# A change to a kernel

A Trainium2 kernel in Tile. Each change is traced through the code before it is run; then its result is given, and at the end why.

## The inputs

From the reference program:

~~~python
D_MODEL = 1024
BATCH = 1
SEQ = 1024
DEPTH = 1
MEM_LEN = 256
NORM_EPS = 1e-6
HALF_STEP = 0.5
D_FF = 2816
RWKV_HEADS = 8
RWKV_HEAD_DIM = 64
RWKV_WIDTH = RWKV_HEADS * RWKV_HEAD_DIM
DECAY_LORA = 64
AAA_LORA = 64
GATE_LORA = 128
RWKV_GN_EPS = 64e-5
RWKV_SIZES = (RWKV_WIDTH, RWKV_WIDTH, RWKV_WIDTH, DECAY_LORA, AAA_LORA, GATE_LORA)
RWKV_COLS = 3 * RWKV_WIDTH + DECAY_LORA + AAA_LORA + GATE_LORA
SWA_Q_HEADS = 8
SWA_KV_HEADS = 2
SWA_GROUP = SWA_Q_HEADS // SWA_KV_HEADS
SWA_HEAD_DIM = 64
SWA_SIZES = (SWA_Q_HEADS * SWA_HEAD_DIM, SWA_KV_HEADS * SWA_HEAD_DIM, SWA_KV_HEADS * SWA_HEAD_DIM)
SWA_COLS = SWA_Q_HEADS * SWA_HEAD_DIM + 2 * SWA_KV_HEADS * SWA_HEAD_DIM
WINDOW = 128
BLOCK = 128
ROPE_THETA = 500000.0
ROPE_DIM = SWA_HEAD_DIM // 4
MEM_HEADS = 4
MEM_HEAD_DIM = 128
MEM_WIDTH = MEM_HEADS * MEM_HEAD_DIM
N_BRANCH = 3
BRANCH_WIDTH = 512
IN_SIZES = (RWKV_COLS, SWA_COLS, MEM_WIDTH, N_BRANCH * D_MODEL)
NEG_INF = -1e30
~~~

The reference program's inputs, by name, type and shape:

~~~text
x: float32 [1, 1024, 1024]
mem: float32 [1, 256, 1024]
positions: int32 [1, 1024]
ffn1_pre_g: float32 [1, 1024]
ffn1_w_in: float32 [1, 1024, 5632]
ffn1_w_out: float32 [1, 2816, 1024]
ffn1_post_g: float32 [1, 1024]
mix_pre_g: float32 [1, 1024]
w_in: float32 [1, 1024, 6144]
gate_b: float32 [1, 3072]
rwkv_mu: float32 [1, 1792]
rwkv_w0: float32 [1, 512]
rwkv_w_up: float32 [1, 64, 512]
rwkv_a0: float32 [1, 512]
rwkv_a_up: float32 [1, 64, 512]
rwkv_g_up: float32 [1, 128, 512]
rwkv_k_k: float32 [1, 512]
rwkv_k_a: float32 [1, 512]
rwkv_r_k: float32 [1, 8, 64]
rwkv_gn_g: float32 [1, 512]
rwkv_gn_b: float32 [1, 512]
swa_sinks: float32 [1, 8]
mem_norm_g: float32 [1, 1024]
mem_w_kv: float32 [1, 1024, 1024]
w_branch: float32 [1, 3, 512, 1024]
w_out: float32 [1, 1024, 1024]
mix_post_g: float32 [1, 1024]
ffn2_pre_g: float32 [1, 1024]
ffn2_w_in: float32 [1, 1024, 5632]
ffn2_w_out: float32 [1, 2816, 1024]
ffn2_post_g: float32 [1, 1024]
~~~

## The kernel

This version passes the check below. Parts that the changes do not touch are left out, as marked.

~~~python
import contextlib
import numpy as np
import concourse.bacc as bacc
import concourse.bass as bass
import concourse.tile as tile
from concourse import mybir
from concourse.bass_utils import run_bass_kernel_spmd
F32 = mybir.dt.float32
F32R = mybir.dt.float32r
I32 = mybir.dt.int32
ALU = mybir.AluOpType
ACT = mybir.ActivationFunctionType
AXX = mybir.AxisListType.X
P = 128
T = 1024
TH = 512
D = 1024
KD = D // P
DFF = 2816
KF = DFF // P
MEM = 256
EPS = 1e-6
KP = KF // 2
OUT_FORMS = (("b11", 0), ("b21", 1), ("t2", "s2"), ("t3", "s3"), ("t4", 3), ("t1", "s1"), ("b22", "s4"))
B_FORM = {b: i for i, (b, _) in enumerate(OUT_FORMS)}
SUMS = ("s1", "s2", "s3", "s4")
LAST_FORM = len(OUT_FORMS) - 1
FIRST = {"ffn1": 9, "ffn2": 13}
PINS = {"ffn1": (78,), "ffn2": (42, 114), "outs": (12,), "mixer": (27, 132), "projection": (21,)}
MIX_FIRST = (12, 13, 8, 4)
FILL = (18, 19, 14, 15)
HALVES = ((0, 0, TH), (1, 0, TH))
TAIL = ((1, 0, TH // 2), (1, TH // 2, TH))
NPAIR = 4
MAIN_PSUM = ("po", "px", "py", "pr", "pgate", "pq", "pb", "pw")
OPS = 8
KEEP = KP - OPS
RAWS = 5
SCRATCH = 1024
FORM_TILES = {"ffn1": 8, "ffn2": 12}
# ... lines 41 to 49 stand in the diff
C = 64
NC_ = T // C
DECAY = float(np.exp(-0.5))
GN_EPS = 64e-5
THETA = 500000.0
def _two_pi_parts():
    rest, parts = 2.0 * np.pi, []
    for _ in range(2):
        parts.append(float(np.ldexp(np.floor(np.ldexp(rest, 8 + 11 * len(parts))), -8 - 11 * len(parts))))
        rest -= parts[-1]
    return parts + [float(np.float32(rest))]
# ... lines 61 to 81 left out
class WindowBlock(Block):
# ... lines 83 to 91 left out
    def scores(self):
        nc, V, S, k = self.nc, self.nc.vector, self.nc.scalar, self.k
        before = P if self.b else 0
# ... lines 95 to 97 left out
        for kv in (0, 1):
            for q in (0, 1):
                ps = k.psum("sc")
                rows = slice(q * 64, q * 64 + 64)
                for j in (0, 1):
                    last = self.mm(ps[:, j * n : (j + 1) * n], self.qs[rows, kv * 2 + j], self.kd[kv][rows, kcols])
# ... lines 104 to 119 left out
        V, S, tc, sc, st = self.nc.vector, self.nc.scalar, self.k.tc, self.sc, self.st
# ... lines 121 to 130 left out
    def turn(self):
        self.pt = self.pool.tile([P, 2, 8, P], F32, tag="pt", name="pt", bufs=2)
        for i in (0, 4):
            ps = self.k.psum("ptr")
            for j in range(4):
                last = self.turned(ps[:, j * P : (j + 1) * P], self.sc[:, i + j])
# ... lines 137 to 142 left out
    def values(self):
        ps = self.k.psum("pv")
        parts = (self.vt[:, self.b - 1], self.vd[:, self.b - 1]) if self.b else (self.vt[:, 0],)
# ... lines 146 to 152 left out
class MemoryBlock(Block):
# ... lines 154 to 158 left out
    def scores(self):
        V, S = self.nc.vector, self.nc.scalar
        scale = float(128 ** -0.5)
        banks = []
        st = self.pool.tile([P, 3, 4], F32, tag="mst", name="mst", bufs=2)
        for a in (0, 1):
            ps = self.k.psum("msc")
            for j in (0, 1):
                last = self.mm(ps[:, j * MEM : (j + 1) * MEM], self.qm[:, 2 * a + j], self.km[:, 2 * a + j])
# ... lines 168 to 171 left out
        for i in range(4):
            S.activation(self.pr[:, i], banks[i // 2][:, (i % 2) * MEM : (i % 2 + 1) * MEM], ACT.Exp, scale=scale,
                         bias=st[:, 1, i : i + 1], accum_out=st[:, 2, i : i + 1])
# ... lines 175 to 177 left out
        return last
    def turn(self):
        self.pt = self.pool.tile([P, 4, 2, P], F32, tag="pt", name="mpt", bufs=2)
        for a in (0, 1):
            ps = self.k.psum("mptr")
            for j in (0, 1):
                for kt in (0, 1):
                    last = self.turned(ps[:, (j * 2 + kt) * P : (j * 2 + kt + 1) * P], self.pr[:, 2 * a + j, kt * P : (kt + 1) * P])
            self.copied = [self.nc.scalar.copy(self.pt[:, 2 * a : 2 * a + 2], ps.rearrange("p (j k c) -> p j k c", j=2, k=2))]
        return last
    def values(self):
        ps = self.k.psum("mpv")
        for h in range(4):
            for kt in (0, 1):
                self.mm(ps[:, h * P : (h + 1) * P], self.vm[:, kt, h * P : (h + 1) * P], self.pt[:, h, kt, :], start=kt == 0, stop=kt == 1)
        self.k.y_out(ps, self.y_d, self.b, self.pool)
# ... lines 194 to 200 stand in the diff
    def gate_order(n):
        return [(0, 0)] + [i for j in range(1, n) for i in ((j, 0), (j - 1, 1))] + [(n - 1, 1)]
    def plan(self):
        io, seq = self.io, []
        for f in ("ffn1", "ffn2"):
            items = [(f + "_gate", i) for i in self.gate_order(FIRST[f])] + [(f + "_rest", j) for j in range(FIRST[f])]
            items += [(f + "_pair", j) for j in range(FIRST[f], KF)]
            items += [(f + "_out", (n, q)) for n in range(len(OUT_FORMS)) for q in range(KP)]
            if f == "ffn1":
                seq += items
# ... lines 211 to 218 stand in the diff
                seq += items
        self.seq = seq
        self.held = None
        self.raws = []
        for name, i in seq:
            f, _, kind = name.partition("_")
# ... lines 225 to 227 left out
            if kind == "gate":
                self.raws.append(io[f + "_in"][i[0]][:, i[1] * KH : (i[1] + 1) * KH])
                continue
            strips = [(f + "_in", i), (f + "_in", i + KF)] if kind else [(name, i)]
            self.raws += [io[n][j][:, a : a + KH] for n, j in strips for a in (0, KH)]
        self.raw_pos, self.raw_ready = 0, []
        self.lead, self.urgent = 300, 1000
# ... lines 235 to 246 left out
        bufs = KEEP if pool else OPS
        pool = pool or self.wpool
        hi = pool.tile([P, 4, P], F32R, tag="w_hi", name="w_hi", bufs=bufs)
        self.nc.scalar.copy(hi, x)
        lo = pool.tile([P, 4, P], F32R, tag="w_lo", name="w_lo", bufs=bufs)
        self.split_last = self.nc.vector.tensor_tensor(lo, x, hi.bitcast(F32), ALU.subtract)
        return hi, lo
    def operands(self):
        V = self.nc.vector
        odd = False
        for name, i in self.seq:
            kind = name.partition("_")[2]
            odd = not odd and kind == "gate"
            a1 = self.raw(RAWS - 1 - (kind == "gate" and not odd))
            if kind == "out":
                kept = name == "ffn2_out" and i[0] == LAST_FORM and i[1] < KEEP
# ... lines 263 to 267 left out
            a2 = self.raw(RAWS - 2)
# ... lines 269 to 271 left out
            if kind in ("rest", "pair"):
                b1, b2 = self.raw(RAWS - 3), self.raw(RAWS - 4)
# ... lines 274 to 287 left out
        with self.tc.high_priority(offset=self.lead if lead is None else lead):
# ... lines 289 to 294 left out
    def take(self, name, i, hold=False):
        if not hold:
            self.op_base = self.op_use
        self.prefetch()
        key, op = self.ops_ready.pop(0)
        assert key == (name, i), (key, name, i)
        self.op_use += 1
        return op
# ... lines 303 to 308 left out
    def vec(self, name, j=0):
        o, n = VOFF[name]
        return self.vecs[:, o + j : o + j + 1]
# ... lines 312 to 318 left out
        for i, _ in enumerate(self.project_steps(w, u, outs)):
# ... lines 320 to 326 left out
    def product(self, ps, w, x, first=False, last=False):
        for k in range(KH):
            self.mm3(ps, tuple(t[:, k] for t in w), x[k], first and k == 0, last and k == KH - 1, skip_group_check=True)
    def psum(self, name="mm"):
        tag = "mm" if name in MAIN_PSUM else "bg"
        return self.pmm.tile([P, TH], F32, tag=tag, name=name, bufs=4)
    def rstd(self, sqs, width, pool, n, between):
        nc = self.nc
        V = nc.vector
        keep = self.tc.keep_in_program_order
        nb = n // P
        ps = self.psum("ps_ms")
# ... lines 339 to 341 left out
        m, y, hm, q = (pool.tile([P, 4], F32, tag="rs" + t, name="rs" + t, bufs=2)[:, :nb] for t in "myhq")
        with self.tc.high_priority(offset=self.lead):
# ... lines 344 to 353 left out
        with self.tc.high_priority(offset=self.lead):
# ... lines 355 to 357 left out
    def last_root(self, sqs, pool):
        nc = self.nc
        V, S = nc.vector, nc.scalar
        keep = self.tc.keep_in_program_order
        nb = sqs[0].shape[1] // P
        ps, out = self.psum("ps_ms"), self.psum("ps_rs")
# ... lines 364 to 368 left out
        with self.tc.high_priority(offset=self.lead):
# ... lines 370 to 378 left out
    def inverse_root(self, sq, pool, between=None):
        nc = self.nc
        n = sq.shape[1]
        hi, lo, y = (pool.tile([P, n], t, tag=f"sq{n}", name=name, bufs=4) for t, name in ((F32R, "sq_hi"), (F32R, "sq_lo"), (F32, "rs")))
        ps = self.psum("ps_rs")[:, :n]
        V, S = nc.vector, nc.scalar
        keep = self.tc.keep_in_program_order
        with self.tc.high_priority(offset=self.lead):
# ... lines 387 to 392 left out
        with self.tc.high_priority(offset=self.lead):
# ... lines 394 to 406 left out
    def split(self, x, hi, lo):
        self.nc.scalar.copy(hi, x)
        self.nc.vector.tensor_tensor(lo, x, hi.bitcast(F32), ALU.subtract)
    def sum_squares(self, xs, pool):
        nc = self.nc
        n = xs[0].shape[1]
        acc = None
        for x in xs:
            sq = pool.tile([P, n], F32, tag=f"sq{n}", name="sq", bufs=4)
            nc.scalar.activation(sq, x, ACT.Square)
            if acc is None:
                acc = sq
            else:
                nc.vector.tensor_tensor(acc, acc, sq, ALU.add)
        return acc
    def pre_norm(self, x, part, gname, u, pool):
        h, lo, hi = part
        xs = [t[h][:, lo:hi] for t in x]
        rs = self.inverse_root(self.sum_squares(xs, pool), pool)
# ... lines 426 to 434 stand in the diff
        out = self.new_u()
        for h in (0, 1):
            for k in range(KD):
                out[k][h] = self.qpool.tile([P, TH], F32, tag="acc", name="acc", bufs=16)
        return out
    def project_first(self, u, h, raws):
        for raw, f in zip(raws, MIX_FIRST):
            w, o = self.strip("win", f), self.psum("pr")
            yield from self.project_steps(w, u, {h: o})
            self.nc.scalar.copy(raw[:, 8 + h * TH : 8 + (h + 1) * TH], o)
    def factors_norm(self, xs, part, gname, pool, between=None, then=None):
        h, lo, hi = part
        xs = [x[h][:, lo:hi] for x in xs]
        rs = self.inverse_root(self.sum_squares(xs, pool), pool, between)
        for k in range(KD) if then else (0, 4, 1, 5, 2, 6, 3, 7):
            self.nc.vector.scalar_tensor_tensor(xs[k], xs[k], self.vec(gname, k), rs, ALU.mult, ALU.mult)
# ... lines 451 to 453 left out
        self.fs = {"b11": [], "b21": []}
# ... lines 455 to 463 left out
    def factors_begin(self, pool):
        fs = self.fs
        for n in ("t2", "b22", "t1"):
            fs[n] = [(self.u_tile(), self.u_tile()) for _ in range(KH)]
        self.t2, self.t3 = ([pool.tile([P, TH], F32, tag="t", name="t", bufs=8) for _ in range(KH)] for _ in (0, 1))
    def quarters(self, xs):
        return ([xs[k + a][h] for k in range(KH)] for h in (0, 1) for a in (0, KH))
    def factors_part(self, xs, part, pool):
        V = self.nc.vector
        fs, t2, t3 = self.fs, self.t2, self.t3
        x11, x21, x12, x22 = self.quarters(xs)
# ... lines 475 to 479 left out
        for k in range(KH):
            t1 = pool.tile([P, TH], F32, tag="up" if k < 2 else "m1", name="t1", bufs=2)
            V.tensor_tensor(*cut(t1, x12[k], x11[k]), ALU.subtract)
            self.split(*cut(t1, *fs["t1"][k]))
    def factors_end(self, xs):
        V = self.nc.vector
        fs = self.fs
        x11, x21, x12, x22 = self.quarters(xs)
# ... lines 488 to 492 left out
        for x, n in ((self.t3, "t3"), (x22, "b22"), (self.t2, "t4")):
            for k in range(KH):
                self.split(x[k], *fs[n][k])
    def ffn_in(self, f, x, form_d, first_d, parts, norm):
        nc, V = self.nc, self.nc.vector
        with self.tc.tile_pool(reuse_waits="tile", name="ffn_in", bufs=2) as pool:
# ... lines 499 to 501 left out
            for part in parts:
# ... lines 503 to 506 left out
            for _ in gates:
                pass
            self.log_table, self.up = False, None
            pairs = []
# ... lines 511 to 518 stand in the diff
        nc, fs, sums = self.nc, self.fs, {}
        for j, part in self.gate_order(FIRST[f]):
            if not part:
                sums[j] = self.psum("px")
            w, x = self.take(f + "_gate", (j, part)), fs["b21" if part else "b11"]
            for k in range(KH):
                self.mm3(sums[j], tuple(t[:, k] for t in w), x[k], not part and k == 0, part > 0 and k == KH - 1, skip_group_check=True)
                yield 3
            tag, bufs = ("gate", 6) if part else ("px", 3)
            t = pool.tile([P, TH], F32, tag=tag, name="first", bufs=bufs)
            with self.tc.high_priority(offset=self.urgent):
                nc.scalar.copy(t, sums[j])
            nc.sync.dma_start(first_d[j, part], t)
    def pinned(self):
        n = self.pins.pop(0) if self.pins else None
        if n is None:
            return contextlib.nullcontext()
        while self.gone < n:
            self.gone += next(self.ahead)
        return self.tc.issue_after(self.last_mm.ins)
# ... lines 539 to 550 stand in the diff
        nc, V = self.nc, self.nc.vector
        a11, a12, a21, a22 = a
        with self.tc.issue_after(behind.ins):
            V.tensor_tensor(a22, a21, a22, ALU.add)
# ... lines 555 to 562 stand in the diff
            self.sums_loads("ffn2", q, a)
            yield
            self.sums_made("ffn2", q, a, self.split_last)
    def unit(self):
        if self.units:
            next(self.units, None)
    def out_forms(self, i, first, second, pool, form_d):
        nc, V = self.nc, self.nc.vector
        (b11, b12), (b21, b22) = first, second
        t2, t3, t4 = (pool.tile([P, TH], F32, tag="t", name=n, bufs=8) for n in ("h2", "h3", "h4"))
        V.tensor_tensor(t3, b22, b12, ALU.subtract)
        V.tensor_tensor(t2, t3, b11, ALU.add)
        V.tensor_tensor(b12, b12, b11, ALU.subtract)
        V.tensor_tensor(t4, b21, t2, ALU.subtract)
        for n, t in (("b11", b11), ("b21", b21), ("t2", t2), ("t3", t3), ("t4", t4), ("t1", b12), ("b22", b22)):
            nc.sync.dma_start(form_d[B_FORM[n], i], t)
    def ffn_in_gate(self, name, j, pool):
        nc, fs = self.nc, self.fs
        px, py = self.psum("px"), self.psum("py")
        self.product(px, self.take(name, j), fs["b11"], True)
        x = pool.tile([P, TH], F32, tag="px", name="m1", bufs=3)
        with self.tc.high_priority(offset=self.urgent):
            nc.scalar.copy(x, px)
        self.product(py, self.take(name, j), fs["b21"], True, True)
        g = pool.tile([P, TH], F32, tag="gate", name="g", bufs=6)
        with self.tc.high_priority(offset=self.urgent):
# ... lines 589 to 591 left out
    def ffn_in_pair(self, f, j, pool, first_d):
        nc, fs = self.nc, self.fs
        V = nc.vector
        ahead = j < FIRST[f]
        name = f + ("_rest" if ahead else "_pair")
        if ahead:
            px = self.psum("px")
            m1 = pool.tile([P, TH], F32, tag="m1", name="m1", bufs=2)
            g0 = pool.tile([P, TH], F32, tag="gate", name="g", bufs=6)
            nc.sync.dma_start(m1, first_d[j, 0])
            nc.sync.dma_start(g0, first_d[j, 1])
        else:
            px, _, g0 = self.ffn_in_gate(name, j, pool)
        def out(ps, what):
            t = pool.tile([P, TH], F32, tag="px", name=what, bufs=3)
            with self.tc.high_priority(offset=self.lead):
                if ahead:
                    V.tensor_tensor(t, ps, m1, ALU.add)
                else:
                    nc.scalar.copy(t, ps)
            return t
        pz = self.psum("pz")
# ... lines 614 to 618 left out
        up = pool.tile([P, TH], F32, tag="up", name="up", bufs=2)
        with self.tc.high_priority(offset=self.lead):
            self.up = V.tensor_tensor(up, px, z, ALU.add)
        self.product(pz, self.take(name, j), fs["b22"], last=True)
        g1 = pool.tile([P, TH], F32, tag="gate", name="g", bufs=6)
# ... lines 624 to 639 left out
        return self.forms.tile([P, TH], F32R, tag="form", name="form", bufs=self.form_extra)
# ... lines 641 to 654 left out
        kept = {}
# ... lines 656 to 674 left out
        self.ffn_out(f, LAST_FORM, nxt, acc, part=TAIL[0], kept=kept)
# ... lines 676 to 683 left out
        for _ in self.ffn_out_steps(*args, **kw):
            pass
    def ffn_out_steps(self, f, n, hid, acc, first=0, end=KH, part=(0, 0, TH), kept=None):
        _, lo, hi = part
# ... lines 688 to 702 left out
        add = lambda out, x: self.nc.vector.tensor_tensor(out, ps, x, ALU.add)
# ... lines 704 to 724 left out
        h, lo, hi = part
# ... lines 726 to 733 left out
    def post_norm(self, acc, part, gcol, xr, pool, save=None):
        nc = self.nc
        h, lo, hi = part
        cols = slice(h * TH + lo, h * TH + hi)
        xs = [acc[k][h][:, lo:hi] for k in range(KD)]
        end = save is self.io["out"]
        last = end and cols.stop == T
        with self.tc.high_priority(offset=self.urgent if end else 0):
# ... lines 742 to 745 left out
        rs = self.last_root(sqs, pool) if last else self.inverse_root(sq, pool, self.between)
# ... lines 747 to 755 left out
        nc, io = self.nc, self.io
        V = nc.vector
# ... lines 758 to 785 left out
        self.half_gb = cp.tile([P, 24], F32, name="half_gb")
# ... lines 787 to 802 left out
        before = cp.tile([P, P], F32, name="is_before")
        nc.gpsimd.memset(before, 1.0)
        nc.gpsimd.affine_select(before, before, [[1, P]], ALU.is_gt, 0.0, base=0, channel_multiplier=-1)
# ... lines 806 to 818 left out
        cur, before = (self.chunked(raw[:, i : i + T], out) for i in (8, 7))
# ... lines 820 to 826 left out
        bufs = 1 if tag == "rawl" else len(MIX_FIRST) - 1
        return self.rawpool.tile([P, T + 8], F32R, tag=tag, name=name, bufs=bufs)[:, :T]
    def halves_split(self, name, x, lo):
        hi = self.raw_part("raw", name + "_hi")
# ... lines 831 to 847 left out
    def rwkv_prep(self, u, pool, pk_d, ab_d, bonus_d, att_d):
        nc = self.nc
        V, S = nc.vector, nc.scalar
        keep = self.tc.keep_in_program_order
        t4 = lambda n: pool.tile([P, T], F32, tag="t4", name=n)
# ... lines 853 to 863 left out
        S.activation(self.sg, gd, ACT.Tanh, scale=0.5)
# ... lines 865 to 867 left out
        t4r = lambda n: pool.tile([P, T], F32R, tag="t4", name=n)
# ... lines 869 to 891 left out
        for p in range(NPAIR):
# ... lines 893 to 952 left out
            else:
                within = {3: lambda: made.append(decays(p + 1))} if p + 1 < NPAIR else {}
# ... lines 955 to 957 left out
        for i, f in enumerate(ATT_BLOCKS[:ATT_FIRST]):
            self.att_block(f, u, att_d, lambda: t4("att"), later["k"] if i == ATT_FIRST - 1 else {})
    def rwkv_invert(self, pool, ab_d, inv_d):
        nc = self.nc
        V = nc.vector
        x = pool.tile([P, C, C], F32, name="inv", bufs=1)
        nc.sync.dma_start(x, ab_d.rearrange("c p q s t -> (c p q) s t"))
        for j in range(1, C - 1):
            n = C - 1 - j
            tmp = pool.tile([P, C * C // 4], F32, tag="itmp", name="itmp", bufs=1)
            t = tmp[:, : j * n].rearrange("p (a b) -> p a b", b=n)
            V.tensor_tensor(t, x[:, j : j + 1, j + 1 :].broadcast_to([P, j, n]), x[:, 0:j, j : j + 1].broadcast_to([P, j, n]), ALU.mult)
# ... lines 970 to 976 stand in the diff
        ROWS = (lo, hi)
        W4 = NPAIR * C
        v3 = lambda ps, a=0: ps[:, a : a + W4].rearrange("p (n t) -> p n t", t=C)
        at = lambda ps, p, q, a=0: ps[ROWS[q], a + p * C : a + (p + 1) * C]
        pairs = [(p, q) for p in range(NPAIR) for q in (0, 1)]
# ... lines 982 to 985 left out
        def load(c):
            n = {"f": tile("f", [NPAIR, 5, C], 3), "d": tile("dinv", [NPAIR, C])}
            nc.sync.dma_start(n["f"], pk_d[c])
            for q in (0, 1):
                nc.sync.dma_start(n["d"][ROWS[q]], inv_d[c, :, q].rearrange("p s t -> s p t"))
            n["gz"] = tile("gz", [2, NPAIR, 2, C])
            for t in ("uv", "sv"):
                n[t] = tile(t, [2, NPAIR, C])
# ... lines 994 to 1008 left out
        def masked(n, a):
            for q in (0, 1):
                rows = slice(0, P) if a else ROWS[1 - q]
                V.tensor_tensor(n["gz"][rows, q, :, a, :], n["grams"][q].rearrange("p (n a t) -> p n a t", a=2, t=C)[rows, :, a, :],
                                self.gmask[rows, a : a + 1, :].broadcast_to([rows.stop - rows.start, NPAIR, C]), ALU.mult)
        def turned(n):
            ps = self.psum("bkt")
            for p in range(NPAIR):
                keep(nc.tensor.transpose(ps[:, p * P : (p + 1) * P], both(n["f"][:, p, 0:2, :]), self.ident))
            S.copy(n["bk"], ps.rearrange("p (n q t) -> p n q t", q=2, t=C))
        def out(c, n):
            ps = self.psum("y")
            for p, q in pairs:
                mm(at(ps, p, q), n["uv"][:, q, p, :], n["gz"][:, q, p, 1, :], start=p == 0, stop=False, skip_group_check=True)
            for p, q in pairs:
                self.behind = mm(at(ps, p, q), n["sv"][ROWS[q], q, p, :], n["f"][ROWS[q], p, 3, :], start=False, stop=p == NPAIR - 1, skip_group_check=True)
# ... lines 1025 to 1030 stand in the diff
        grams(n)
        masked(n, 1)
        turned(n)
        before = None
        for c in range(NC_):
            last = c == NC_ - 1
            nxt = None if last else load(c + 1)
            wc = self.wc[:, c, :].rearrange("p n -> p n ()")
            ps = self.psum("z")
# ... lines 1040 to 1042 left out
            z = tile("z", [NPAIR, C])
            V.tensor_copy(z, v3(ps))
            sw = tile("sw", [NPAIR, C])
            for q in (0, 1):
                G.tensor_tensor(sw[ROWS[q]], n["sv"][ROWS[q], q], wc[ROWS[q]].broadcast_to([64, NPAIR, C]), ALU.mult)
            py = out(c - 1, before) if c else self.psum("y")
# ... lines 1049 to 1052 left out
            if not last:
                values(nxt, py)
# ... lines 1055 to 1057 left out
                    mm(at(ps, p, q), n["bk"][:, p, q, :], n["uv"][:, q, p, :])
                t = tile("ts", [NPAIR, C])
                V.tensor_tensor(t, v3(ps), wc.broadcast_to([P, NPAIR, C]), ALU.mult)
                for q in (0, 1):
                    V.tensor_tensor(nxt["sv"][ROWS[q], q], t[ROWS[q]], sw[ROWS[q]], ALU.add)
# ... lines 1063 to 1069 stand in the diff
        keep = self.tc.keep_in_program_order
        rs = pool.tile([P, NPAIR, T], F32, name="yrs", bufs=1)
        fin = lambda name: pool.tile([P, TH], F32, tag="fin", name=name, bufs=3)
        halves = [(p, slice(h * TH, (h + 1) * TH)) for p in range(NPAIR) for h in (0, 1)]
        squares = []
        flat = lambda n: pool.tile([P, NPAIR, 5, C], F32R, tag="f", name=n, bufs=3).rearrange("p n a t -> p (n a t)")
        sg, up = tuple(flat("sg_" + n)[:, :T] for n in ("hi", "lo")), flat("g_up")
        up = up[:, : NPAIR * P], up[:, NPAIR * P : 2 * NPAIR * P]
        def square(i):
            if i < len(halves):
                p, cols = halves[i]
                sq, hi, lo = (pool.tile([P, TH], t, tag=name, name=name, bufs=2) for t, name in ((F32, "ysq"), (F32R, "ysq_hi"), (F32R, "ysq_lo")))
                nc.gpsimd.tensor_tensor(sq, y[:, p, cols], y[:, p, cols], ALU.mult)
                keep(S.activation(hi, y[:, p, cols], ACT.Square))
                V.tensor_tensor(lo, sq, hi.bitcast(F32), ALU.subtract)
# ... lines 1085 to 1097 left out
        for p in range(NPAIR):
            keep(S.activation(rs[:, p], rs[:, p], ACT.Exp, scale=-0.5))
        for h in (0, 1):
            self.split(self.sg[:, h * TH : (h + 1) * TH], *(x[:, h * TH : (h + 1) * TH] for x in sg))
        self.split(self.g_up, *up)
# ... lines 1103 to 1105 left out
        for i, (p, cols) in enumerate(halves):
            bo = fin("bo_in")
            nc.sync.dma_start(bo, bonus_d[p][:, cols])
            r = rs[:, p, cols]
            V.scalar_tensor_tensor(r, y[:, p, cols], self.vec("rwkv_gn_g", p), r, ALU.mult, ALU.mult)
            V.scalar_tensor_tensor(r, r, self.vec("rwkv_gn_b", p), bo, ALU.add, ALU.add)
            pg = self.psum("gup")
            for n, (w, x) in enumerate(((0, 0), (0, 1), (1, 0))):
                end = keep(nc.tensor.matmul(pg, up[w][:, p * P : (p + 1) * P], sg[x][:, cols], start=n == 0, stop=n == 2))
            V.scalar_tensor_tensor(r, pg, 0.25, r, ALU.mult, ALU.mult)
# ... lines 1116 to 1121 stand in the diff
        self.gate_out(g, ps, pool, gate_d)
    def gate_out(self, g, ps, pool, gate_d):
        if self.held is not None:
            self.held.append(lambda: self.gate_out(g, ps, pool, gate_d))
            return
        t = pool.tile([P, T], F32, tag="gate", name="gate", bufs=2)
        for h in (0, 1):
            self.nc.scalar.activation(t[:, h * TH : (h + 1) * TH], ps[h], ACT.Tanh, scale=0.5, bias=self.half_gb[:, g : g + 1])
        self.nc.sync.dma_start(gate_d[g], t)
    def filling(self, u, pool, gate_d, y_d):
        for g in range(GATES_EARLY, 22):
            ps = {h: self.psum("pgate") for h in (0, 1)}
            yield from self.project_steps(self.strip("win", 24 + g), u, ps)
            self.gate_out(g, ps, pool, gate_d)
# ... lines 1136 to 1139 left out
        ws = [self.strip("win", 24 + g, n > 0) for n, g in enumerate(gs)]
        ps = [{h: self.psum("pgate") for h in (0, 1)} for _ in gs]
# ... lines 1142 to 1157 left out
    def start(self, x, pool, km_d, vm_d):
        nc, tc, io = self.nc, self.tc, self.io
        V = nc.vector
# ... lines 1161 to 1165 left out
        strips = []
# ... lines 1167 to 1189 left out
        def keys(h, ks=range(KD)):
# ... lines 1191 to 1219 left out
        ps = col = None
        self.fs = {"b11": [], "b21": []}
# ... lines 1222 to 1233 left out
        rs = pool.tile([P, MEM], F32, name="mem_rs", bufs=1)
# ... lines 1235 to 1246 left out
        nc, io = self.nc, self.io
        V = nc.vector
# ... lines 1249 to 1261 left out
        nc.scalar.activation(cos, n, ACT.Sin, scale=-1.0, bias=self.half_pi)
        V.tensor_scalar(sin, sin, self.rope_c[:, 1:2], None, ALU.mult)
    def rotate(self, x, sw, cos, sin):
        V = self.nc.vector
# ... lines 1266 to 1272 left out
    def att_block(self, f, u, att_d, tile, within={}):
        for i, _ in enumerate(self.att_steps(f, u, att_d, tile, (1,) if f in FILL else (0, 1))):
            if i in within:
                within[i]()
    def att_steps(self, f, u, att_d, tile, halves):
        nc = self.nc
        ps = {h: self.psum("pq") for h in halves}
        yield from self.project_steps(self.strip("win", f), u, ps)
# ... lines 1281 to 1285 left out
    def attention(self, blocks, lumps, others):
        blocks[0].load()
        blocks[1].load()
        self.fill(50, self.behind)
        self.fill(lumps[0], blocks[0].scores())
        for i, (block, n) in enumerate(zip(blocks, lumps)):
            first = n * 2 // 3 if isinstance(block, MemoryBlock) else n // 2
            if i + 1 < len(blocks):
                mm = blocks[i + 1].scores()
                if i + 2 < len(blocks):
                    blocks[i + 2].load()
                self.fill(first, mm)
            else:
                first = 0
            if i:
                blocks[i - 1].values()
            mm = block.turn()
            if i + 1 < len(blocks):
                blocks[i + 1].soft(block.copied)
            for f in others.get(i, ()):
                f()
            self.fill(n - first, mm)
        blocks[-1].values()
# ... lines 1309 to 1320 left out
    def branch(self, i, y, pool, gate_d, mg, halves=(0, 1), between=None):
        for q in range(4):
            w = self.strip("wb", 4 * i + q)
            parts = [(h,) for h in halves] if q == 0 or q == 3 and between else [halves]
# ... lines 1325 to 1333 left out
        V = nc.vector
# ... lines 1335 to 1338 left out
            g = pool.tile([P, TH], F32, tag="gate", name="gin", bufs=4) if i == BRANCHES[2] else self.wide()[:, :n]
# ... lines 1340 to 1352 left out
    def mixer_first(self, u, pool, att_d):
        self.first = [self.raw_tile(f == 12) for f in MIX_FIRST]
        yield from self.project_first(u, 0, self.first)
        for f in FILL:
            yield from self.att_steps(f, u, att_d, lambda: pool.tile([P, TH], F32, tag="gate", name="att", bufs=2), (0,))
        yield from self.project_first(u, 1, self.first)
    def mixer(self, u, cp, close_raws, att_d, gate_d, km_d, vm_d):
        nc, tc, io = self.nc, self.tc, self.io
        pk_d = tc.dram_tile([NC_, P, NPAIR, 5 * C], F32, name="pk_d")
        ab_d = tc.dram_tile([NC_, NPAIR, 2, C, C], F32, name="ab_d")
        inv_d = tc.dram_tile([NC_, NPAIR, 2, C, C], F32, name="inv_d")
        bonus_d = tc.dram_tile([NPAIR, P, T], F32, name="bonus_d")
# ... lines 1365 to 1384 stand in the diff
                self.fill(8, self.solved)
                last()
                self.rwkv_finish(pool, y, bonus_d, y_d[0])
            with tc.tile_pool(reuse_waits="tile", name="att", bufs=1) as ap, tc.tile_pool(name="attw", bufs=2) as pool:
                cos = ap.tile([P, T], F32, name="cos")
                sin = ap.tile([P, T], F32, name="sin")
                kd = [ap.tile([P, T], F32, name=f"kd{i}") for i in (0, 1)]
                vt = ap.tile([P, T // P, P], F32, name="vt")
                vd = ap.tile([P, T // P - 1, P], F32, name="vd")
# ... lines 1394 to 1398 left out
                opened = contextlib.ExitStack()
                self.widepool = opened.enter_context(tc.tile_pool(reuse_waits="tile", name="wide", bufs=4))
                self.units = self.sums_beside()
                values_in = contextlib.ExitStack()
                def tables():
                    for t in sws:
                        nc.gpsimd.memset(t, 0.0)
                    with tc.tile_pool(reuse_waits="tile", name="tables", bufs=1) as p2:
                        self.rope_tables(p2, cos, sin)
                def keys():
                    with tc.tile_pool(reuse_waits="tile", name="kv", bufs=1) as p2:
# ... lines 1410 to 1419 left out
                def load_values():
                    v["pool"] = p2 = values_in.enter_context(tc.tile_pool(reuse_waits="tile", name="v", bufs=1))
                    v["in"] = p2.tile([P, T], F32, name="v_in")
                    nc.sync.dma_start(v["in"], att_d[1])
                def turn_values():
                    for a in (0, 1):
                        ps = self.psum("vtr")
# ... lines 1427 to 1429 left out
                        nc.scalar.copy(vt[:, a * 4 : a * 4 + 4], ps.rearrange("p (b c) -> p b c", c=P))
                    nc.vector.tensor_tensor(vd, vt[:, 1:], vt[:, : T // P - 1], ALU.subtract)
                    values_in.close()
                    self.yin = opened.enter_context(tc.tile_pool(reuse_waits="tile", name="yin", bufs=4))
# ... lines 1434 to 1440 stand in the diff
                opened.close()
                mg = self.mg
        return mg, gate_d, y_d
    def last_branches(self, mg, gate_d, y_d):
        merged = self.new_u()
        with self.tc.tile_pool(reuse_waits="tile", name="branch", bufs=2) as pool:
            tiles = (lambda: pool.tile([P, TH], F32R, tag="y", name="y", bufs=8),
                     lambda: self.qpool.tile([P, TH], F32R, tag="acc", name="y", bufs=16))
            with self.tc.high_priority(offset=self.urgent):
                y = self.load_y(y_d[BRANCHES[2]], tiles, lambda: pool.tile([P, TH], F32, tag="yin", name="yin", bufs=8))
            for h in (0, 1):
                self.added = []
                for _ in self.branch(BRANCHES[2], y, pool, gate_d, mg, (h,)):
                    pass
                for o in range(KD):
                    last = h == 1 and o == KD - 1
# ... lines 1457 to 1463 left out
    def u_by_half(self, dtype):
        out = self.new_u()
        for h in (0, 1):
            for k in range(KD):
                out[k][h] = self.u_tile(dtype)
        return out
    def out_projection(self, merged, acc, h):
        for o in range(KD):
            w = self.strip("wout", o)
            ps = self.psum("pw")
            for k in range(KD):
                self.mm3(ps, self.block(w, k), merged[k][h], k == 0, k == KD - 1)
                yield 3
            self.nc.scalar.copy(acc[o][h], ps)
    def build(self):
        nc, tc, io = self.nc, self.tc, self.io
        with contextlib.ExitStack() as outer, tc.tile_pool(reuse_waits="tile", name="consts", bufs=1) as cp, \
# ... lines 1481 to 1486 stand in the diff
            self.vecs = cp.tile([P, NVEC], F32, name="vecs")
            nc.scalar.dma_start(self.vecs, io["vecs"])
            self.ones = cp.tile([P, 1], F32, name="ones")
            nc.vector.memset(self.ones, 1.0)
            self.post1 = cp.tile([P, 8], F32, name="post1")
# ... lines 1492 to 1502 left out
            att_d = tc.dram_tile([10, P, T], F32, name="att_d")
            h1 = tc.dram_tile([P, KD, T], F32, name="h1")
            h2 = tc.dram_tile([P, KD, T], F32, name="h2")
            gate_d = tc.dram_tile([24, P, T], F32, name="gate_d")
# ... lines 1507 to 1512 stand in the diff
            u = self.new_u()
            with quarters() as self.qpool:
                x = self.acc_tiles()
                with tc.tile_pool(reuse_waits="tile", name="start", bufs=1) as pool:
                    self.start(x, pool, km_d, vm_d)
                self.ffn_in("ffn1", x, form_d, first_d, HALVES[1:], lambda part, pool: self.factors_norm(x, part, "ffn1_pre_g", pool))
                consts, raws = contextlib.ExitStack(), contextlib.ExitStack()
                mixc = consts.enter_context(tc.tile_pool(reuse_waits="tile", name="mixc", bufs=1))
                self.rawpool = raws.enter_context(tc.tile_pool(reuse_waits="tile", name="raws", bufs=len(MIX_FIRST)))
                self.mixer_consts(mixc)
                with tc.tile_pool(reuse_waits="tile", name="ffn_out", bufs=2) as pool, \
                     tc.tile_pool(reuse_waits="tile", name="forms", bufs=8) as self.forms:
                    acc = self.new_u()
                    first = self.mixer_first(u, pool, att_d)
                    for part in self.ffn_outs("ffn1", form_d, acc):
                        if part == HALVES[1]:
                            self.look_ahead(first, PINS["mixer"])
# ... lines 1530 to 1537 left out
            with quarters() as self.qpool:
# ... lines 1539 to 1545 left out
                with tc.tile_pool(reuse_waits="tile", name="out_proj", bufs=2) as pool:
# ... lines 1547 to 1558 left out
                with tc.tile_pool(reuse_waits="tile", name="ffn_out", bufs=2) as pool, \
                     tc.tile_pool(reuse_waits="tile", name="keep", bufs=OPS) as self.keep, \
                     tc.tile_pool(reuse_waits="tile", name="forms", bufs=8) as self.forms:
# ... lines 1562 to 1569 left out
    blocks = w.reshape(KP, 2, P, 2, KH, P).transpose(3, 1, 4, 0, 2, 5)
# ... lines 1571 to 1596 left out
        "win": _strips(g["w_in"][0]),
# ... lines 1598 to 1605 left out
    io = {}
    for name, a in arrays.items():
        io[name] = nc.dram_tensor(f"in_{name}", a.shape, mybir.dt.from_np(a.dtype), kind="ExternalInput").ap()
# ... lines 1609 to 1618 left out
~~~

## The check

Each version is built for the chip and then run in the instruction-level simulator with its race detector on. The run must end, and the outputs must be finite and agree with the reference within bounds. A version can fail by a data race, a semaphore race, a deadlock, NaN or inf, wrong values, a read of memory that it has not written, or a refusal by the build. The simulator fills memory that was never written with NaN and refuses most reads of bytes that still belong to an earlier tile. Tile gives a tile its slot at its first write; tiles of one tag take their slots in the order in which the code first writes them, while other ready work may be reordered; a deadlock over slots is found when the kernel is built.

## Change 1, to the kernel above

~~~diff
--- before.py
+++ after.py
@@ -41,9 +41,12 @@
 KH = KD // 2
 BRANCHES = (0, 2, 1)
 ATT_BLOCKS = (18, 19, 14, 15, 16, 17, 20, 21, 22, 23)
-GATES_EARLY = 10
-LUMPS = (30, 54)
-GATES_FIRST = 8
+GATES_EARLY = 17
+LUMPS = (18, 36)
+GATES_FIRST = 14
+ATT_PAIRS = ((16, 17), (20, 21), (22, 23))
+WIN_PAIRS = ATT_PAIRS + tuple((24 + g, 25 + g) for g in range(0, GATES_FIRST, 2))
+SECOND_UNITS = 8
 ATT_FIRST = 2
 ATT_ROW = {f: i for i, f in enumerate(ATT_BLOCKS)}
 NEG = -1e30
@@ -194,7 +197,12 @@
 class Builder:
     def __init__(self, nc, tc, io):
         self.nc, self.tc, self.io = nc, tc, io
+    def win_halves(self, i):
+        return [self.io["win"][f][:, a : a + KH] for f in WIN_PAIRS[i] for a in (0, KH)]
     def out_strip(self, f, n, q):
+        if f == "win":
+            a1, a2, _, b2 = self.win_halves(n)
+            return (a1, a2, *(self.win_sum_d[n, m] for m in (1, 0, 2, 3)), b2)[q]
         a = OUT_FORMS[n][1]
         return self.sum_d[f][SUMS.index(a), q] if a in SUMS else self.io[f + "_out"][a, q]
     @staticmethod
@@ -211,8 +219,10 @@
                 first = [("win", f) for f in MIX_FIRST]
                 seq += first + [("win", f) for f in FILL] + first
                 seq += [("win", f) for p in range(NPAIR) for f in (4 + p, p, 8 + p) if f not in MIX_FIRST]
-                seq += [("win", j) for j in ATT_BLOCKS]
-                seq += [("win", 24 + g) for g in range(24)]
+                seq += [("win", j) for j in FILL]
+                seq += [("win", 24 + GATES_FIRST)]
+                seq += [("win_out", (i, n)) for i in range(len(WIN_PAIRS)) for n in range(7)]
+                seq += [("win", 24 + g) for g in range(GATES_FIRST + 1, 24)]
                 seq += [("wb", 4 * i + q) for i in BRANCHES + BRANCHES[2:] for q in range(4)]
                 seq += [("wout", o) for o in range(KD)] * 2
             else:
@@ -426,9 +436,9 @@
         for k in range(KD):
             if lo == 0:
                 u[k][h] = self.u_tile(), self.u_tile()
-            t = pool.tile([P, TH], F32, tag="un", name="un", bufs=2)[:, : hi - lo]
-            self.nc.vector.scalar_tensor_tensor(t, xs[k], self.vec(gname, k), rs, ALU.mult, ALU.mult)
-            self.split(t, *(y[:, lo:hi] for y in u[k][h]))
+            self.nc.vector.scalar_tensor_tensor(xs[k], xs[k], self.vec(gname, k), rs, ALU.mult, ALU.mult)
+            self.split(xs[k], *(y[:, lo:hi] for y in u[k][h]))
+            self.nc.sync.dma_start(self.xn_d[:, k, h * TH + lo : h * TH + hi], xs[k])
     def u_tile(self, dtype=F32R):
         return self.upool.tile([P, TH], dtype, tag="u", name="u")
     def acc_tiles(self):
@@ -511,8 +521,13 @@
             for j in range(KF):
                 *pair, made = self.ffn_in_pair(f, j, pool, first_d)
                 pairs.append(pair)
-                if f == "ffn1" and FIRST[f] <= j < FIRST[f] + KP:
-                    self.sums_made(f, j - FIRST[f], self.sums_loads(f, j - FIRST[f], self.sums_tiles(pool)), made)
+                if f == "ffn1" and j >= FIRST[f]:
+                    i = j - FIRST[f]
+                    if i < SECOND_UNITS:
+                        self.sums_made("win", i, self.sums_loads("win", i, self.sums_tiles(pool, f"sq{TH}")), self.up)
+                    what = (f, i) if i < KP else ("win", i - KP + SECOND_UNITS)
+                    if what[1] < len(WIN_PAIRS):
+                        self.sums_made(*what, self.sums_loads(*what, self.sums_tiles(pool)), made)
                 if j % 2:
                     self.out_forms(j // 2, *pairs[-2:], pool, form_d)
     def gates_begin(self, f, pool, first_d):
@@ -539,12 +554,13 @@
     def look_ahead(self, steps, pins):
         self.ahead, self.pins, self.gone = steps, list(pins), 0
     def sums_loads(self, f, q, a):
+        parts = self.win_halves(q) if f == "win" else [self.io[f + "_out"][n, q] for n in range(4)]
         with self.tc.issue_after(self.loaded.ins):
-            for n, t in enumerate(a):
-                self.nc.sync.dma_start(t, self.io[f + "_out"][n, q])
+            for x, t in zip(parts, a):
+                self.nc.sync.dma_start(t, x)
         return a
-    def sums_tiles(self, pool):
-        return [pool.tile([P, KH, P], F32, tag="ws", name="ws", bufs=4) for _ in range(4)]
+    def sums_tiles(self, pool, tag="ws"):
+        return [pool.tile([P, KH, P], F32, tag=tag, name="ws", bufs=4) for _ in range(4)]
     def wide(self):
         return self.widepool.tile([P, T], F32, tag="wide", name="gin", bufs=4)
     def sums_made(self, f, q, a, behind):
@@ -555,8 +571,8 @@
             V.tensor_tensor(a21, a11, a21, ALU.subtract)
             V.tensor_tensor(a11, a22, a11, ALU.subtract)
             V.tensor_tensor(a12, a12, a11, ALU.subtract)
-        for n, t in zip(SUMS, (a22, a11, a21, a12)):
-            nc.sync.dma_start(self.sum_d[f][SUMS.index(n), q], t)
+        for n, t in enumerate((a22, a11, a21, a12)):
+            nc.sync.dma_start(self.win_sum_d[q, n] if f == "win" else self.sum_d[f][n, q], t)
     def sums_beside(self):
         for q in range(KP):
             a = [t[:, i * TH : (i + 1) * TH].rearrange("p (k c) -> p k c", c=P) for t in (self.wide(), self.wide()) for i in (0, 1)]
@@ -970,7 +986,7 @@
             V.tensor_tensor(x[:, 0:j, j + 1 :], x[:, 0:j, j + 1 :], t, ALU.add)
         V.memset(x.rearrange("p s t -> p (s t)")[:, :: C + 1], 1.0)
         nc.sync.dma_start(inv_d.rearrange("c p q s t -> (c p q) s t"), x)
-    def rwkv_chain(self, pool, pk_d, inv_d, y):
+    def rwkv_chain(self, pool, pk_d, inv_d):
         nc = self.nc
         V, S, G = nc.vector, nc.scalar, nc.gpsimd
         lo, hi = slice(0, 64), slice(64, 128)
@@ -1025,6 +1041,7 @@
             S.copy(y[:, :, c * C : (c + 1) * C], v3(ps))
             return ps
         n = load(0)
+        y = pool.tile([P, NPAIR, T], F32, name="y", bufs=1)
         G.memset(n["sv"][lo, 0], 0.0)
         G.memset(n["sv"][hi, 1], 0.0)
         values(n, self.psum("y"))
@@ -1063,7 +1080,7 @@
                 masked(nxt, 1)
                 turned(nxt)
             before, n = n, nxt
-        return lambda: out(NC_ - 1, before)
+        return y, lambda: out(NC_ - 1, before)
     def rwkv_finish(self, pool, y, bonus_d, ya_d):
         nc = self.nc
         V, S = nc.vector, nc.scalar
@@ -1116,6 +1133,65 @@
             nc.sync.dma_start(ya_d[:, p, cols], r)
             if i % 2:
                 self.fill(10, end)
+    def mix_forms(self, u, pool, parts):
+        V = self.nc.vector
+        tile = lambda: pool.tile([P, TH], F32R, tag="mix_form", name="mix_form", bufs=8 * KH)
+        fs = {"b11": [u[k][0] for k in range(KH)]}
+        for n, h in (("b21", 0), ("b22", 1)):
+            fs[n] = [u[k][h] for k in range(KH, KD)]
+        for n in ("t2", "t1", "t3", "t4"):
+            fs[n] = [(tile(), tile()) for _ in range(KH)]
+        with self.tc.high_priority(offset=self.lead):
+            for k in range(KH):
+                x12, x22, x11, x21 = (parts() for _ in range(4))
+                for t, j, h in ((x12, k, 1), (x22, k + KH, 1), (x11, k, 0), (x21, k + KH, 0)):
+                    self.nc.sync.dma_start(t, self.xn_d[:, j, h * TH : (h + 1) * TH])
+                V.tensor_tensor(x22, x22, x12, ALU.subtract)
+                V.tensor_tensor(x12, x12, x11, ALU.subtract)
+                V.tensor_tensor(x11, x22, x11, ALU.add)
+                V.tensor_tensor(x21, x21, x11, ALU.subtract)
+                for n, x in (("t2", x11), ("t1", x12), ("t3", x22), ("t4", x21)):
+                    self.split(x, *fs[n][k])
+        return fs
+    def win_pair(self, i, fs, parts, out, att_d, gate_d):
+        nc, V = self.nc, self.nc.vector
+        px, py, pz = self.psum("px"), self.psum("py"), self.psum("pz")
+        first, second = out(), out()
+        halves = (slice(0, TH), slice(TH, T))
+        strips = WIN_PAIRS[i]
+        def part(n, form, ps, *flags):
+            self.product(ps, self.take("win_out", (i, n)), fs[form], *flags)
+        def kept(ps):
+            t = parts()
+            with self.tc.high_priority(offset=self.lead):
+                nc.scalar.copy(t, ps)
+            return t
+        def made(n, t, h, ps, x=None):
+            t, f = t[:, halves[h]], strips[n]
+            with self.tc.high_priority(offset=self.lead):
+                if x is not None:
+                    V.tensor_tensor(t, ps, x, ALU.add)
+                if f >= 24:
+                    g = f - 24
+                    nc.scalar.activation(t, ps if x is None else t, ACT.Tanh, scale=0.5, bias=self.half_gb[:, g : g + 1])
+                elif x is None:
+                    nc.scalar.copy(t, ps)
+        part(0, "b11", px, True)
+        x = kept(px)
+        part(1, "b21", py, True, True)
+        made(0, first, 0, py, x)
+        part(2, "t2", px)
+        u1 = kept(px)
+        part(3, "t1", pz, True)
+        z = kept(pz)
+        part(4, "t3", px)
+        made(1, second, 1, px, z)
+        part(5, "b22", pz, False, True)
+        made(0, first, 1, pz, u1)
+        part(6, "t4", px, False, True)
+        made(1, second, 0, px)
+        for f, t in zip(strips, (first, second)):
+            nc.sync.dma_start(gate_d[f - 24] if f >= 24 else att_d[ATT_ROW[f]], t)
     def gate_block(self, g, u, pool, gate_d):
         ps = {h: self.psum("pgate") for h in (0, 1)}
         self.project(self.strip("win", 24 + g), u, ps)
@@ -1365,20 +1441,27 @@
         y_d = [tc.dram_tile([P, 4, T], F32, name=f"y{i}_d") for i in range(3)]
         self.wc = cp.tile([P, NC_, NPAIR], F32, name="wc")
         self.sg = cp.tile([P, T], F32, name="sg")
+        over = contextlib.ExitStack()
+        beside = over.enter_context(tc.tile_pool(reuse_waits="tile", name="mix_parts", bufs=5, side="right"))
+        parts = lambda: beside.tile([P, TH], F32, tag="part", name="part")
         with tc.tile_pool(reuse_waits="tile", name="prep", bufs=8) as pool:
             self.rwkv_prep(u, pool, pk_d, ab_d, bonus_d, att_d)
         close_raws()
         with tc.tile_pool(reuse_waits="tile", name="gates", bufs=2) as gp:
-            with tc.tile_pool(reuse_waits="tile", name="inv", bufs=1) as pool:
+            out = lambda: gp.tile([P, T], F32, tag="gate", name="att", bufs=2)
+            with tc.tile_pool(reuse_waits="tile", name="inv", bufs=1) as pool, \
+                 tc.tile_pool(reuse_waits="tile", name="mix_forms", bufs=1) as forms:
+                fs = self.mix_forms(u, forms, parts)
+                for f in FILL[ATT_FIRST:]:
+                    self.att_block(f, u, att_d, out)
+                self.gate_block(GATES_FIRST, u, gp, gate_d)
                 self.rwkv_invert(pool, ab_d, inv_d)
-            for f in ATT_BLOCKS[ATT_FIRST:]:
-                self.att_block(f, u, att_d, lambda: gp.tile([P, T], F32, tag="gate", name="att", bufs=2))
-            for g in range(GATES_FIRST):
-                self.gate_block(g, u, gp, gate_d)
+                for i in range(len(WIN_PAIRS)):
+                    self.win_pair(i, fs, parts, out, att_d, gate_d)
+            over.close()
             with tc.tile_pool(reuse_waits="tile", name="chain", bufs=2) as pool:
-                y = pool.tile([P, NPAIR, T], F32, name="y", bufs=1)
-                last = self.rwkv_chain(pool, pk_d, inv_d, y)
-                for g in range(GATES_FIRST, GATES_EARLY):
+                y, last = self.rwkv_chain(pool, pk_d, inv_d)
+                for g in range(GATES_FIRST + 1, GATES_EARLY):
                     self.gate_block(g, u, gp, gate_d)
                 self.held = []
                 self.fills, self.missing = self.filling(u, gp, gate_d, y_d), 0
@@ -1434,7 +1517,7 @@
                 nb = T // P
                 blocks = [MemoryBlock(self, pool, b, att_d=att_d, km=km, vm=vm, y_d=y_d[2]) for b in range(nb)]
                 blocks += [WindowBlock(self, pool, b, att_d=att_d, sws=sws, tables=(cos, sin), kd=kd, vt=vt, vd=vd, y_d=y_d[1]) for b in range(nb)]
-                self.attention(blocks, [42, 34] + [LUMPS[0]] * (nb - 2) + [LUMPS[1]] * nb, {0: [tables], 1: [keys], 2: [load_values], 4: [turn_values]})
+                self.attention(blocks, [26, 20] + [LUMPS[0]] * (nb - 2) + [LUMPS[1]] * nb, {0: [tables], 1: [keys], 2: [load_values], 3: [turn_values]})
                 for _ in self.fills:
                     pass
                 assert next(self.units, None) is None
@@ -1481,6 +1564,7 @@
              tc.tile_pool(reuse_waits="tile", name="w", bufs=1) as self.wpool, \
              tc.tile_pool(reuse_waits="tile", name="pmm", bufs=8, space=bass.MemoryType.PSUM) as self.pmm:
             self.sum_d = {f: tc.dram_tile([len(SUMS), KP, P, KH, P], F32, name=f + "_sum_d") for f in ("ffn1", "ffn2")}
+            self.win_sum_d = tc.dram_tile([len(WIN_PAIRS), len(SUMS), P, KH, P], F32, name="win_sum_d")
             self.plan()
             self.log_table, self.units, self.between = False, None, None
             self.pins, self.up, self.added = [], None, []
@@ -1507,6 +1591,7 @@
             km_d = tc.dram_tile([P, 4, MEM], F32, name="km_d")
             vm_d = tc.dram_tile([P, 2, 512], F32, name="vm_d")
             form_d = tc.dram_tile([len(OUT_FORMS), KP, P, TH], F32, name="form_d")
+            self.xn_d = tc.dram_tile([P, KD, T], F32, name="xn_d")
             first_d = tc.dram_tile([max(FIRST.values()), 2, P, TH], F32, name="first_d")
             self.upool = outer.enter_context(tc.tile_pool(reuse_waits="tile", name="u", bufs=32, side="right"))
             quarters = lambda: tc.tile_pool(reuse_waits="tile", name="quarters", bufs=16, side="right")
~~~

### Trace

1. Hunks in order.
- Constants: `GATES_EARLY` 17, `GATES_FIRST` 14, `LUMPS` (18, 36), three `ATT_PAIRS`, ten `WIN_PAIRS`, `SECOND_UNITS` 8.
- `win_halves`/`out_strip`: raw views of `win` and of the new DRAM `win_sum_d`.
- `plan`: operand order for the mixer.
- `pre_norm`: scales `xs` in place, drops tag `un`, stores to `xn_d`.
- `ffn_in`: extra weight-sum units in tag `sq512`.
- `sums_loads`, `sums_made`: accept "win"; `sums_tiles` takes a tag.
- `rwkv_chain`: makes `y` itself, after `load(0)`, and returns it.
- `mix_forms`, `win_pair`: new, with tags `mix_form` (32 slots) and `part` (5), PSUM `px`, `py`, `pz`.
- `mixer`: new pool order. Attention: new lumps, `turn_values` at 3.
- `build`: `win_sum_d` and `xn_d`.

2. Are all ten sum units written? `FIRST["ffn1"]` is 9 and KF 22, so i runs 0..12. The first branch writes win 0..7. The second writes ffn1 0..10 for i=0..10, then at i=11 `("win", 11 - 11 + 8)` = 8, and at i=12 win 9. `len(WIN_PAIRS)` = 3+7 = 10. Every `win_sum_d[q, 0..3]` is written during `ffn_in`, well before the mixer reads it.

3. Weight algebra. `win_halves` gives a11, a12 from the first strip and a21, a22 from the second. `sums_made` leaves S1 = a21+a22 in a22, S3 = a11-a21 in a21, S2 = S1-a11 in a11 and S4 = a12-S2 in a12. The stored order (a22, a11, a21, a12) makes indices 0..3 equal S1, S2, S3, S4. `out_strip` returns for q=0..6: a11, a12, S2, S1, S3, S4, a22.

4. Activation algebra. `mix_forms`: x22 becomes B22-B12 = T3, x12 becomes B12-B11 = T1, x11 becomes T3+B11 = T2, and x21 becomes B21-T2 = T4. Each overwrite comes after the last use of the old value: x11 is read for T1 before it is replaced. Loads use j=k or k+KH and h=1,1,0,0, which match x12, x22, x11, x21.

5. `win_pair`, pair 0 (strips 16, 17). px = a11·B11, copied to x; py = a12·B21; first half 0 = sum = C11. px adds S2·T2, copied to u1. pz = S1·T1, copied to z. px adds S3·T3; second half 1 = px+z = C22. pz adds S4·B22; first half 1 = pz+u1 = C12. px adds a22·T4; second half 0 = C21 = a11B11+S2T2+S3T3+a22(B21-T2). Expanding the B11 terms: a11+S2+S3-a22 = a11+(a21+a22-a11)+(a11-a21)-a22 = a11, but the a11B11 term ought to vanish from C21 unless it belongs there.

6. That last expansion needs correction: C21 = a21B11+a22B21 is wanted. T3 = B22-B12 holds no B11, so S3 does not enter. B11 coefficient: a11+S2-a22 = a21. B21: a22. B22: S2+S3-a22 = 0. B12: -S2-S3+a22 = 0. The result is right. The same bookkeeping gives C12 a B12 coefficient of -S2+S1 = a11 and a B22 coefficient of S2+S4 = a12, with B11 at a11+S2-S1 = 0. Correct.

7. Accumulation flags. px starts with first=True, then no flags, and last only at part 6. pz starts at part 3 and ends at part 5. px, py, pz are separate banks (tags mm, mm, bg), so no start clears another group's bits. The Trainium skill's PSUM page allows a synchronised read of a partial sum inside a group, and Tile orders the `kept` copies against the following matmuls. Scalar and Vector both may read PSUM; each Vector add has one PSUM input and one SBUF input.

8. Operand order against `assert key == (name, i)`. Prep takes 18, 19; then `FILL[2:]` takes 14, 15; then gate 14 is strip 38; then (i, n) for n=0..6. The chain takes gates 15, 16, `filling` 17..21, and 22, 23 follow. The plan has `FILL`, 24+14, win_out, then 15..23. They agree. The raw builder for kind "out" is in left-out lines; it must call `out_strip`.

9. Coverage of outputs: att strips 16, 17, 20..23 and gates 0..13 come from pairs, with `gate_d[f - 24]` and `att_d[ATT_ROW[f]]`. The others come from the old path. Gate values use the same Tanh, scale and bias as `gate_out`.

10. `pre_norm` in place: does anything need the old acc? `post_norm` saves it to `h1`, and the overwrite waits for that DMA as a tracked WAR. `mixer` receives only `u`. Both parts, (0,0,512) and (1,0,512), write their columns of `xn_d`, so all 8×1024 are there before `mix_forms` reads. The call sites are left out.

11. Slots. `part`: at k=0 four tiles, at k=1 the first takes slot 5 and the second waits for one of the four of k=0, whose readers (subtract and split) depend on nothing later. In a pair three parts are live, fewer than 5. `gate` has two slots for first and second; the next pair waits for the two stores. `mix_form`: 4·4·2 = 32 tiles in 32 slots. `sq512`: four tiles of 2 KiB in four slots, the norm's tiles released before. No cycle appears.

12. Space in the inv phase: u 64, weights 32, raw strips about 10, parts 10, gates 8, inv 16+4, forms 64, a total of 208 KiB before constants. The Trainium skill gives about 208 KiB after a 16 KiB descriptor scratch, but `SCRATCH = 1024` suggests a smaller carveout out of 224 KiB. Constants with `sg` (4 KiB) add perhaps 8 to 12 KiB. The exact total cannot be formed, since the constant tiles are left out; this is the least certain point. Prep also grows by 10 KiB.

13. Pool stacks: `beside` is on the right above `u`, closed before the chain. On the left raws close after prep; forms close before inv. In `rwkv_chain` the nested `out` reads `y`, bound before its first call at c=1.

14. Fill supply falls from twelve gates to five (576 to 240 matmuls), and lumps fall with it. `turn_values`, which opens `self.yin`, moves to block 3. The v pool is opened at block 2 and closed at 3 with nothing opened between. Whether the chain's fills reach branch 0 before that is decided in left-out lines; the move is in the safe direction. The calls of `unit` are also unseen.

15. Weighing: the algebra, order, coverage and slots close. The riskiest new access is the read of `win_sum_d` by the weight stream, closed by `what = (f, i) if i < KP else ("win", i - KP + SECOND_UNITS)`. Remaining risks are SBUF space and fill timing. The forecast is a pass.

Verdict before the run: it passes the check (chance of passing: 77 in 100).

### Result

The version produced NaN or inf.

~~~text
NonfiniteError: ffn1_sum_d_66 has 65536 nan elements, 100%
~~~

## Why change 1 failed

Another version passed the same check. Against the failing version:

~~~diff
--- before.py
+++ after.py
@@ -526,7 +526,7 @@
                     if i < SECOND_UNITS:
                         self.sums_made("win", i, self.sums_loads("win", i, self.sums_tiles(pool, f"sq{TH}")), self.up)
                     what = (f, i) if i < KP else ("win", i - KP + SECOND_UNITS)
-                    if what[1] < len(WIN_PAIRS):
+                    if what[0] == f or what[1] < len(WIN_PAIRS):
                         self.sums_made(*what, self.sums_loads(*what, self.sums_tiles(pool)), made)
                 if j % 2:
                     self.out_forms(j // 2, *pairs[-2:], pool, form_d)
~~~

`KP = KF // 2` is 11 and `FIRST["ffn1"]` is 9, so `i = j - FIRST[f]` runs 0 to 12. At i = 10, `what = (f, i) if i < KP else ...` gives ("ffn1", 10). The guard `if what[1] < len(WIN_PAIRS):` then asks 10 < 10, because `WIN_PAIRS` has 3 + 7 = 10 entries. The bound meant for "win" units therefore also cuts the last ffn1 unit. `sums_made` never stores `sum_d["ffn1"][n, 10]` for any of the four sums.

`plan` still lists `(f + "_out", (n, q))` for q in `range(KP)`, and `out_strip` returns `self.sum_d[f][SUMS.index(a), q]` for the forms t1, t2, t3 and b22. At q = 10 that reads DRAM no one wrote. The reported 65536 elements are 128·4·128, one whole [P, KH, P] strip, entirely NaN. That the strip named is one with q = 10 is likely, since the message gives only `ffn1_sum_d_66`.

The repair's `what[0] == f or` admits the unit and its stores, which is a cure. With it the guard excludes nothing: the win units reached are 8 and 9.

A chip would be harmed: by the code, the feed-forward product would use whatever that DRAM held as weights. This is not run on a chip. The deciding rule, that the simulator fills memory that was never written with NaN, is the check's; the missing write is in the code.

The trace in hindsight. Step 2 went wrong. It says "The second writes ffn1 0..10 for i=0..10", which follows the line `what = (f, i) if i < KP else ("win", i - KP + SECOND_UNITS)` but never applies the next one, `if what[1] < len(WIN_PAIRS):`, to the ffn1 units. The step even counts `len(WIN_PAIRS)` as 10, and uses it only to confirm that win 0 to 9 are written. It assumed that the guard concerned win units alone. Putting i = 10 through both lines gives 10 < 10, false.

The removed condition `FIRST[f] <= j < FIRST[f] + KP` had admitted all eleven units, and comparing the two would have shown the loss. Step 15 then named the `what` line as the one that closes the riskiest access, again without its guard. That was true for `win_sum_d` but left the older reader of `sum_d` unasked.

The win coverage in step 2 and the coefficients in step 6 recount correctly, and the latter already corrects the expansion in step 5.

To carry over. When a change lets one loop and one guard serve two families of work units, run each family's last index through every condition, and compare the units written with the range its old reader still walks.
